# A change to a kernel

A Trainium2 kernel in Tile. Each change is traced through the code before it is run; then its result is given, and at the end why.

## The inputs

From the reference program:

~~~python
D_MODEL = 2048
BATCH = 1
SEQ = 512
DEPTH = 1
MIX_WIDTH = D_MODEL
ATTN_WIDTH = MIX_WIDTH // 2
DELTA_WIDTH = MIX_WIDTH - ATTN_WIDTH
ATTN_HEAD_DIM = 64
N_ATTN_HEADS = ATTN_WIDTH // ATTN_HEAD_DIM
N_KV_HEADS = N_ATTN_HEADS // 4
GQA_GROUP = N_ATTN_HEADS // N_KV_HEADS
WINDOW = 128
ATTN_BLOCK = 128
NEG_INF = -1e30
N_BUCKETS = 32
MAX_DISTANCE = 128
DELTA_HEAD_DIM = 128
N_DELTA_HEADS = DELTA_WIDTH // DELTA_HEAD_DIM
CONV_WIDTH = 4
CHUNK = 64
D_FF = 4 * D_MODEL
DN_ALPHA = (2.0 * DEPTH) ** 0.25
DN_BETA = (8.0 * DEPTH) ** -0.25
LN_EPS = 1e-5
RMS_EPS = 1e-6
COL_ATTN_Q = N_ATTN_HEADS * ATTN_HEAD_DIM
COL_ATTN_KV = N_KV_HEADS * ATTN_HEAD_DIM
COL_DELTA_QKV = 3 * DELTA_WIDTH
COL_DELTA_SCALAR = N_DELTA_HEADS
COL_DELTA_Z = DELTA_WIDTH
N_IN_COLS = COL_ATTN_Q + 2 * COL_ATTN_KV + COL_DELTA_QKV + 2 * COL_DELTA_SCALAR + COL_DELTA_Z
kernel_name = "hymba_swa_sink_gdn_deepnorm"
_drawn_inputs = setup_inputs
def setup_inputs(seed: int = 0) -> dict:
    key = jax.random.key(seed)
    ks = jax.random.split(key, 16)
    f32 = jnp.float32
    x = jax.random.normal(ks[0], (BATCH, SEQ, D_MODEL), f32)
    w_in = jax.random.normal(ks[1], (DEPTH, D_MODEL, N_IN_COLS), f32) * D_MODEL ** -0.5
    conv_w = jax.random.normal(ks[2], (DEPTH, CONV_WIDTH, 1, COL_DELTA_QKV), f32) * CONV_WIDTH ** -0.5
    a_log = jnp.log(jax.random.uniform(ks[3], (DEPTH, N_DELTA_HEADS), f32, 1.0, 16.0))
    dt = jnp.exp(jax.random.uniform(ks[4], (DEPTH, N_DELTA_HEADS), f32, math.log(1e-3), math.log(1e-1)))
    dt_bias = dt + jnp.log(-jnp.expm1(-dt))
    delta_norm_w = 1.0 + 0.02 * jax.random.normal(ks[5], (DEPTH, DELTA_HEAD_DIM), f32)
    attn_sinks = 0.5 * jax.random.normal(ks[6], (DEPTH, N_ATTN_HEADS), f32)
    rel_bias = 0.5 * jax.random.normal(ks[7], (N_BUCKETS, N_ATTN_HEADS), f32)
    w_o = jax.random.normal(ks[8], (DEPTH, MIX_WIDTH, D_MODEL), f32) * (MIX_WIDTH ** -0.5 * DN_BETA)
    ln1_g = 1.0 + 0.02 * jax.random.normal(ks[9], (DEPTH, D_MODEL), f32)
    ln1_b = 0.02 * jax.random.normal(ks[10], (DEPTH, D_MODEL), f32)
    w_up = jax.random.normal(ks[11], (DEPTH, D_MODEL, D_FF), f32) * D_MODEL ** -0.5
    w_down = jax.random.normal(ks[12], (DEPTH, D_FF, D_MODEL), f32) * (D_FF ** -0.5 * DN_BETA)
    ln2_g = 1.0 + 0.02 * jax.random.normal(ks[13], (DEPTH, D_MODEL), f32)
    ln2_b = 0.02 * jax.random.normal(ks[14], (DEPTH, D_MODEL), f32)
    return {"x": x, "w_in": w_in, "conv_w": conv_w, "a_log": a_log, "dt_bias": dt_bias,
            "delta_norm_w": delta_norm_w, "attn_sinks": attn_sinks, "rel_bias": rel_bias,
            "w_o": w_o, "ln1_g": ln1_g, "ln1_b": ln1_b, "w_up": w_up, "w_down": w_down,
            "ln2_g": ln2_g, "ln2_b": ln2_b}
def setup_inputs(seed=0):
    import zlib
    import numpy as np
    out = dict(_drawn_inputs(seed))
    spreads = {}
    factors = {'delta_norm_w': 8.0,
     'attn_sinks': 32.018,
     'ln1_g': 2.673,
     'ln1_b': 2.728,
     'ln2_g': 7.702,
     'ln2_b': 7.738,
     'rel_bias': 4.371}
    for name, (base, spread) in spreads.items():
        noise = np.random.default_rng([zlib.crc32(name.encode()), seed]).standard_normal(out[name].shape)
        drawn = base * np.exp(spread * noise) if base else spread * noise
        out[name] = __import__('jax').numpy.asarray(drawn.astype(out[name].dtype))
    for name, factor in factors.items():
        out[name] = (out[name] * factor).astype(out[name].dtype)
    return out
~~~

## The kernel

This version passes the check below. Parts that the changes do not touch are left out, as marked.

~~~python
import math
from collections import deque
from contextlib import ExitStack
import concourse.bass as bass
import concourse.tile as tile
from concourse import mybir
from concourse._compat import with_exitstack
F32 = mybir.dt.float32
F32R = mybir.dt.float32r
I32 = mybir.dt.int32
AF = mybir.ActivationFunctionType
ALU = mybir.AluOpType
PSUM = bass.MemoryType.PSUM
DRAM = bass.MemoryType.DRAM
P = 128
S = 512
D = 2048
KT = D // P
TT = S // P
NH = 16
HD = 64
NKV = 4
NDH = 8
FF = 8192
ALPHA = 2.0 ** 0.25
RMS_EPS = 1e-6
LN_EPS = 1e-5
QCOL = 0
KCOL = 1024
VCOL = 1280
DQCOL = 1536
DKCOL = 2560
DVCOL = 3584
ABCOL = 4608
ZCOL = 4624
LEVS = (4, 5)
BS = 16
REP = 384
NREP = 32
FIRST = (0, 3, 4, 2, 1, 5, 6)
ORDER = (0, 3, 4, 6, 2, 1, 5)
PAIR = {0: ("a", (0, 0, 1)), 3: ("e", (0, 0, 1)), 4: ("f", (1, 1, 1)), 6: ("f", (0, 1, 1)),
        2: ("a", (0, 1, -1)), 1: ("a", (1, 1, -1)), 5: ("a", (1, 0, 1))}
LONE = {0: ("a", (0, 0, 1)), 1: ("d", (1, 1, -1)), 2: ("a", (1, 0, 1), (1, 1, -1), (0, 1, -1)),
        3: ("e", (0, 0, 1)), 4: ("f", (1, 1, 1)), 5: ("d", (1, 0, 1)), 6: ("f", (0, 1, 1))}
FINISH = ("AAAA", "AAAA", "AAAA", "ABDD")
@with_exitstack
def hymba_layer(ctx: ExitStack, tc: tile.TileContext, i, out, dbg=None):
    nc = tc.nc
    x, w_in, w_o, w_up, w_down = i["x"], i["w_in"], i["w_o"], i["w_up"], i["w_down"]
    const = ctx.enter_context(tc.tile_pool(name="const", bufs=1))
    small = ctx.enter_context(tc.tile_pool(name="small", bufs=2))
    mm = ctx.enter_context(tc.tile_pool(name="mm", bufs=4, space=PSUM))
    aux = ctx.enter_context(tc.tile_pool(name="aux", bufs=4, space=PSUM))
    dram = ctx.enter_context(tc.tile_pool(name="dram", bufs=1, space=DRAM))
    actp = ctx.enter_context(tc.tile_pool(name="actp", bufs=8))
    fp = None
    def slot(pool):
        return pool.tile([P, 2048], F32R, tag="F" if pool is fp else "slot", name="slot")
    def halves(t):
        return t.rearrange("p (a k s) -> p a k s", a=2, k=2)
    def op_view(t):
        return t.rearrange("p (a k s) -> p a k s", a=2, k=4)
    def act_tiles():
        hs, ls = [], []
        for _ in range(8):
            v = halves(slot(actp))
            hs += [v[:, 0, 0, :], v[:, 0, 1, :]]
            ls += [v[:, 1, 0, :], v[:, 1, 1, :]]
        return hs, ls
    xH, xL = act_tiles()
    resp = ctx.enter_context(tc.tile_pool(name="resp", bufs=1, side="right"))
    mix = resp.tile([P, KT, S], F32, name="mix")
    y = mix.rearrange("p k s -> p (k s)").rearrange("p (t d) -> p t d", t=TT)
    wp = ctx.enter_context(tc.tile_pool(name="wp", bufs=2, side="right"))
    def bank(name):
        return aux.tile([P, 512], F32, tag="aux", name=name)
    def mmbank(name):
        return mm.tile([P, 512], F32, tag="mm", name=name)
    def v3(ap):
        return ap.rearrange("p (t c) -> p t c", t=TT)
    def mul3(ps, wh, wl, xh, xl, start, stop, more=False):
        for a, b, first, last in ((wh, xh, start, False), (wh, xl, False, False), (wl, xh, False, stop)):
            nc.tensor.matmul(ps, a, b, start=first, stop=last, skip_group_check=more)
    def split(hi, lo, src):
        nc.scalar.activation(hi, src, AF.Copy)
        nc.vector.tensor_tensor(out=lo, in0=src, in1=hi.bitcast(F32), op=ALU.subtract)
    class Stream:
        def __init__(self, pool, raws, cuts):
            kinds = ("raw", "T", "W")
            self.loads, self.free, self.live = ({k: deque() for k in kinds} for _ in range(3))
            self.ops, self.ready = deque(), deque()
            self.raws, self.last, self.n_cut, self.n_op = {}, {}, 0, 0
            self.cut_free, self.used, self.kept = deque(), [], None
            self.base = pool.tile([P, raws, 1024], F32, name="raws", bufs=1)
            self.free["raw"].extend(self.base[:, j, :] for j in range(raws))
            self.n_raw = raws
            self.room(pool.tile([P, cuts, 2048], F32R, name="cuts", bufs=1))
        def room(self, t):
            self.cut_free.extend(t[:, j, :] for j in range(t.shape[1]))
        def block(self, *srcs, tag="raw", gate=0):
            key = len(self.last)
            self.last[key] = None
            self.loads[tag].append((key, srcs, gate))
            return key
        def add(self, keys, make=None, dst=None, then=None):
            for k in keys:
                self.last[k] = self.n_op
            self.ops.append((keys, make, dst, then))
            self.n_op += 1
        def load(self, tag):
            live, loads, free = self.live[tag], self.loads[tag], self.free[tag]
            while live and self.last[live[0][0]] < self.n_cut:
                free.append(live.popleft()[1])
            if not loads or loads[0][2] > self.n_cut:
                return False
            other = self.loads[{"raw": "W", "W": "raw"}.get(tag, tag)]
            ahead = bool(other) and other[0][0] < loads[0][0]
            if tag == "raw" and ahead:
                return False
            if not free:
                raw, pairs = self.free["raw"], self.free["W"]
                if tag == "W" and not ahead and len(raw) == self.n_raw:
                    raw.clear()
                    free.extend(self.base[:, j:j + 2, :] for j in range(0, self.n_raw, 2))
                elif tag == "raw":
                    pair = next((t for t in pairs if t is not self.kept), None)
                    if pair is not None:
                        self.free["W"] = deque(t for t in pairs if t is not pair)
                        free.extend(pair[:, j, :] for j in range(2))
            if not free:
                return False
            key, srcs, _ = loads.popleft()
            tok = free.popleft()
            if tag == "W":
                raw = tok
                nc.sync.dma_start(raw, srcs[0])
            else:
                a = srcs[0].shape[1]
                raw = tok.rearrange("p (a b) -> p a b", a=a)
                n = 1024 // a // len(srcs)
                for j, src in enumerate(srcs):
                    nc.sync.dma_start(raw[:, :, j * n:(j + 1) * n], src)
            self.raws[key] = raw
            live.append((key, tok))
            return True
        def cut(self):
            if not self.ops:
                return False
            keys, make, dst, then = self.ops[0]
            if any(k not in self.raws for k in keys) or (dst is None and not self.cut_free):
                return False
            self.ops.popleft()
            src = [self.raws[k] for k in keys]
            src = make(*src) if make else src[0]
            tok = None
            if callable(dst):
                dst = dst()
            if dst is None:
                tok = self.cut_free.popleft()
                if len(src.shape) == 4:
                    v = tok.rearrange("p (h k n c) -> p h k n c", h=2, k=2, n=2)
                    split(v[:, 0], v[:, 1], src)
                    v = tok.rearrange("p (h k c) -> p h k c", h=2, k=2)
                else:
                    v = tok.rearrange("p (h a b) -> p h a b", h=2, a=src.shape[1])
                    split(v[:, 0], v[:, 1], src)
                dst = v[:, 0], v[:, 1]
            else:
                split(*dst, src)
            if then:
                what, nxt_ = then
                to = src
                if len(src.shape) == 4:
                    to, nxt_, kh = self.raws[keys[0]], *nxt_
                    to = to[:, :, kh * 512:(kh + 1) * 512]
                    nxt_ = nxt_[:, :, kh * 512:(kh + 1) * 512]
                if what == "add":
                    nc.gpsimd.dma_start(to, nxt_, accum_op=ALU.add)
                else:
                    nc.sync.dma_start(to, nxt_)
            self.ready.append((*dst, tok))
            self.n_cut += 1
            return True
        def pump(self):
            while self.load("raw") or self.load("T") or self.load("W") or self.cut():
                pass
        def get(self, n=1):
            self.cut_free.extend(t for t in self.used if t is not None)
            self.used = []
            out = []
            for _ in range(n):
                self.pump()
                hi, lo, tok = self.ready.popleft()
                self.used.append(tok)
                out.append((hi, lo))
            self.pump()
            return out if n > 1 else out[0]
    def rows_cols(src, r0, c0, n_rows, n_cols):
        return src[r0:r0 + n_rows, c0:c0 + n_cols].rearrange("(k p) c -> p k c", p=P)
    ws = Stream(wp, 4, 2)
    def rsqrt(yy, xx, n):
        iv = small.tile([P, n], I32, tag=f"rs_i{n}", name="rs_i")
        nc.vector.tensor_scalar(out=iv, in0=xx.bitcast(I32), scalar1=1, scalar2=None,
                                op0=ALU.logical_shift_right)
        nc.vector.tensor_scalar(out=iv, in0=iv, scalar1=-1, scalar2=0x5F3759DF,
                                op0=ALU.mult, op1=ALU.add)
        t = small.tile([P, n], F32, tag=f"rs_t{n}", name="rs_t")
        cur = iv.bitcast(F32)
        for _ in range(3):
            nc.vector.scalar_tensor_tensor(out=t, in0=cur, scalar=-0.5, in1=cur,
                                           op0=ALU.mult, op1=ALU.mult)
            nc.vector.tensor_tensor(out=t, in0=t, in1=xx, op=ALU.mult)
            nc.vector.scalar_tensor_tensor(out=yy, in0=t, scalar=1.5, in1=cur,
                                           op0=ALU.add, op1=ALU.mult)
            cur = yy
    fronts, chains = deque(), deque()
    def tick():
        for q in (fronts, chains):
            while q:
                try:
                    next(q[0])
                    break
                except StopIteration:
                    q.popleft()
    eye = const.tile([P, P], F32, name="eye")
    nc.sync.dma_start(eye, i["eye"])
    ident = eye
    pca = ExitStack()
    consta = pca.enter_context(tc.tile_pool(name="consta", bufs=1))
    xld = ExitStack()
    xlp = xld.enter_context(tc.tile_pool(name="xlp", bufs=4))
    xr = x.rearrange("(t p) d -> p t d", p=P)
    xcs = {}
    def load_x(c):
        xc = xlp.tile([P, TT, 256], F32, tag="xc", name="xc")
        nc.sync.dma_start(xc, xr[:, :, c * 256:(c + 1) * 256])
        xcs[c] = xc
    def x_tile(kt):
        xc = xcs[kt // 2]
        k0 = (kt % 2) * P
        ps = bank("ps_xt")
        for t in range(TT):
            nc.tensor.transpose(ps[:, t * P:(t + 1) * P], xc[:, t, k0:k0 + P], ident)
        split(xH[kt], xL[kt], ps)
# ... lines 246 to 252 left out
    def proj(before=None, ticks=1):
        pss = [mmbank(f"pj{f}") for f in range(2)]
        for u in range(4):
            for k in range(4):
                kt = u * 4 + k
                if before is not None:
                    before(kt)
                if k == 0:
                    hi, lo = ws.get()
                for f in range(2):
                    fs = slice(f * P, (f + 1) * P)
                    mul3(pss[f], hi[:, k, fs], lo[:, k, fs], xH[kt], xL[kt],
                         kt == 0, kt == KT - 1)
                for _ in range(ticks):
                    tick()
        return pss
    load_x(0)
    ws.load("raw")
    load_x(1)
    load_x(2)
    rep = dram.tile([NH, (NREP + 1) * REP], F32, name="rep")
    rel = xlp.tile([33, NH], F32, tag="rel", name="rel", bufs=1)
    hot = xlp.tile([33, REP], F32, tag="hot", name="hot", bufs=1)
    def load_bias():
        nc.sync.dma_start(rel[0:32, :], i["rel"])
        nc.sync.dma_start(hot, i["hot"])
        nc.vector.tensor_scalar(out=rel[0:32, :], in0=rel[0:32, :], scalar1=-1.0, scalar2=None,
                                op0=ALU.mult)
        nc.vector.memset(rel[32:33, :], 1e30)
    def make_bias():
        ps = bank("ps_vec")
        nc.tensor.matmul(ps[0:NH, 0:REP], rel, hot, start=True, stop=True)
        vec = xlp.tile([NH, REP], F32, tag="vec", name="vec", bufs=1)
        nc.vector.tensor_copy(vec, ps[0:NH, 0:REP])
        nc.gpsimd.dma_start(rep.rearrange("h (r m) -> h r m", m=REP)[:, 0:NREP, :],
                            vec.unsqueeze(1).broadcast_to([NH, NREP, REP]))
    def load_bias_of(dst, h):
        for q0 in range(0, P, NREP):
            o = P - 1 - q0
            src = rep[h, o:o + NREP * (REP - 1)].rearrange("(q m) -> q m", m=REP - 1)
            nc.gpsimd.dma_start(dst[q0:q0 + NREP, :], src[:, 0:256])
    def first_x(kt):
        if kt == 0:
            for k in range(3):
                x_tile(k)
        if kt % 2 == 0 and kt // 2 + 3 < 8:
            load_x(kt // 2 + 3)
        if kt + 3 < KT:
            x_tile(kt + 3)
        if kt == 8:
            load_bias()
        if kt == 12:
            make_bias()
# ... lines 306 to 308 left out
    cvp = cv.enter_context(tc.tile_pool(name="cvp", bufs=2))
    pat = ExitStack()
    at = pat.enter_context(tc.tile_pool(name="at", bufs=2))
    kd = at.tile([P, NKV, S], F32, name="kd", bufs=1)
    vt = at.tile([P, TT, 2, P], F32, name="vt", bufs=1)
    for f in range(2):
        nc.scalar.activation(kd[0:64, 2 * f, :], kps[f][0:64, :], AF.Copy)
        nc.scalar.activation(kd[64:128, 2 * f + 1, :], kps[f][64:128, :], AF.Copy)
        nc.gpsimd.dma_start(kd[64:128, 2 * f, :], kd[0:64, 2 * f, :])
        nc.gpsimd.dma_start(kd[0:64, 2 * f + 1, :], kd[64:128, 2 * f + 1, :])
    cst = consta.tile([P, 6, P], F32, name="cst")
    nc.sync.dma_start(cst, i["cst"])
    triu, negm = cst[:, 0, :], cst[:, 1, :]
    lev = {l: cst[:, 2 + n, :] for n, l in enumerate(LEVS)}
    eyes = cst[0:64, 4:6, :].rearrange("p a b -> p (a b)").rearrange("p (i c) -> p i c", i=BS)
    ones = consta.tile([P, P], F32, name="ones")
    nc.vector.memset(ones, 1.0)
    convw = consta.tile([P, 24, 4], F32, name="convw")
    nc.sync.dma_start(convw, i["conv"])
    lnT = const.tile([P, 2, KT], F32, name="lnT")
    nc.sync.dma_start(lnT, i["ln1T"])
    dnw = consta.tile([P, 1], F32, name="dnw")
    nc.sync.dma_start(dnw, i["dnw"])
    nc.vector.tensor_scalar(out=dnw, in0=dnw, scalar1=0.5, scalar2=None, op0=ALU.mult)
    rows = consta.tile([P, 3, 16], F32, name="rows")
    nc.sync.dma_start(rows, i["rows"].partition_broadcast(P))
    sink, dtb, alog = rows[:, 0, :], rows[:, 1, 0:8], rows[:, 2, 0:8]
    nsink = consta.tile([P, NH], F32, name="nsink")
    nc.vector.tensor_scalar(out=nsink, in0=sink, scalar1=-1.0, scalar2=None, op0=ALU.mult)
    negA = consta.tile([P, 8], F32, name="negA")
    nc.scalar.activation(negA, alog, AF.Exp)
    nc.vector.tensor_scalar(out=negA, in0=negA, scalar1=-1.0, scalar2=None, op0=ALU.mult)
    beta = consta.tile([P, TT, 8], F32, name="beta")
    G_c = consta.tile([P, TT, 8], F32, name="G_c")
    eG = consta.tile([P, TT, 8], F32, name="eG")
    eL = consta.tile([P, TT, 8], F32, name="eL")
    eD = consta.tile([P, TT, 8], F32, name="eD")
    grow = dram.tile([TT * 8, P], F32, name="grow")
    def ab_front():
        wab = at.tile([P, KT, 16], F32, tag="pT", name="wab")
        nc.sync.dma_start(wab, w_in[:, ABCOL:ABCOL + 16].rearrange("(k p) c -> p k c", p=P))
        whl = at.tile([P, KT, 2, 16], F32R, tag="pT", name="whl")
        split(whl[:, :, 0, :], whl[:, :, 1, :], wab)
# ... lines 352 to 357 left out
        abT = at.tile([32, S], F32, tag="vf", name="abT")
# ... lines 359 to 363 left out
        ab = at.tile([P, TT, 16], F32, name="ab", bufs=1)
# ... lines 365 to 370 left out
        def stile(name):
            return at.tile([P, TT, 8], F32, tag="s_" + name, name=name, bufs=1)
# ... lines 373 to 375 left out
        ey = stile("ey")
        nc.vector.scalar_tensor_tensor(out=ey, in0=xa, scalar=-1.0, in1=xa, op0=ALU.mult, op1=ALU.min)
        nc.scalar.activation(ey, ey, AF.Exp)
        yield
# ... lines 380 to 397 left out
        gflat = g_c.rearrange("p t h -> p (t h)")
        nc.tensor.matmul(psG[:, 0:32], triu, gflat, start=True, stop=True)
        nc.tensor.matmul(psG[:, 32:64], ones, gflat, start=True, stop=True)
        gfl = G_c.rearrange("p t h -> p (t h)")
        nc.vector.tensor_copy(gfl, psG[:, 0:32])
# ... lines 403 to 410 left out
        gT = at.tile([32, P], F32, name="gT", bufs=1)
        nc.vector.tensor_copy(gT, psr[0:32, 0:P])
        nc.gpsimd.dma_start(grow, gT)
        yield
    fronts.append(ab_front())
    vps = proj()
    def v_front(vps):
        vfs = []
        for f in range(2):
            vf = at.tile([P, S], F32, tag="vf", name="vf")
# ... lines 421 to 430 left out
    def attend(f, ps_q):
        e = f // 2
        vf_, vh = e // 2, (e % 2) * 64
        qT = at.tile([P, S], F32, tag="qT", name="qT")
        nc.scalar.activation(qT, ps_q, AF.Copy, scale=-0.125)
        nmax, ssum, esk, lg, pT, bias = ([None] * 2 for _ in range(6))
        for a in range(2):
            h = 2 * f + a
            bias[a] = at.tile([P, 256], F32, tag="bias", name="bias")
            load_bias_of(bias[a], h)
            nmax[a] = small.tile([P, TT], F32, tag="nmax", name="nmax")
            ssum[a] = small.tile([P, TT], F32, tag="ssum", name="ssum")
            esk[a] = small.tile([P, TT], F32, tag="esk", name="esk")
            lg[a] = at.tile([P, TT, 256], F32, tag="lg", name="lg")
            pT[a] = at.tile([P, TT, 2, P], F32, tag="pT", name="pT")
# ... lines 446 to 515 left out
    ch = pd.enter_context(tc.tile_pool(name="ch", bufs=2))
    H2 = range(2)
    tri = dram.tile([2, P, TT * P], F32, name="tri")
    inv = dram.tile([2, P, TT * P], F32, name="inv")
    def diagonal(m, a, t):
        v = m[a, 0, t * P:t * P + 1]
        return bass.AP(v.tensor, v.offset, [[BS * TT * P + BS, P // BS], [TT * P, BS], [1, BS]])
    def t2(tag, name, bufs=None):
        return ch.tile([P, TT, P], F32, tag=tag, name=name, bufs=bufs)
    def conv_silu2(ps, wi, tag, bufs):
        acc = cvp.tile([P, S], F32, tag="acc", name="acc")
        nc.scalar.activation(acc, ps, AF.Copy, scale=convw[:, wi, 3:4])
        for j in (1, 2, 3):
            nc.vector.scalar_tensor_tensor(
                out=acc[:, j:], in0=ps[:, :S - j], scalar=convw[:, wi, 3 - j:4 - j],
                in1=acc[:, j:], op0=ALU.mult, op1=ALU.add)
        th = cvp.tile([P, S], F32, tag="th", name="th")
        nc.scalar.activation(th, acc, AF.Tanh, scale=0.5)
        s2 = cvp.tile([P, S], F32, tag=tag, name="s2", bufs=bufs)
        nc.vector.scalar_tensor_tensor(out=s2, in0=th, scalar=1.0, in1=acc, op0=ALU.add, op1=ALU.mult)
        return s2
    def transposed(src, name):
        ps = bank(name)
        for t in range(TT):
            nc.tensor.transpose(ps[:, t * P:(t + 1) * P], src[:, t * P:(t + 1) * P], ident)
        return ps
    def sumsq(acc, src):
        for t in range(TT):
            jk = ch.tile([P, P], F32, tag="jk", name="jk")
            nc.scalar.activation(jk, src[:, t, :], AF.Square, accum_out=acc[:, t:t + 1])
    def col(t, a, c):
        return c[:, t, a:a + 1]
    def front(role, st, pss, pr):
# ... lines 549 to 568 left out
        if role == 1:
            ssk = st["ss"][:, 1, :, :].rearrange("p a t -> p (a t)")
            nc.vector.tensor_scalar(out=ssk, in0=ssk, scalar1=4 * RMS_EPS, scalar2=None, op0=ALU.add)
            rk = small.tile([P, 2, TT], F32, tag="rk", name="rk")
            rkf = rk.rearrange("p a t -> p (a t)")
            rsqrt(rkf, ssk, 8)
            ink = small.tile([P, 2, TT], F32, tag="ink", name="ink")
# ... lines 576 to 579 left out
            c1 = small.tile([P, TT, 2], F32, tag="c1", name="c1")
            c2 = small.tile([P, TT, 2], F32, tag="c2", name="c2")
            n1 = small.tile([P, TT, 2], F32, tag="n1", name="n1")
            n2 = small.tile([P, TT, 2], F32, tag="n2", name="n2")
# ... lines 584 to 591 left out
    def delta(pr, st):
        heads = [2 * pr, 2 * pr + 1]
        qT, kT, _ = st["s2"]
# ... lines 595 to 629 left out
        def masked(a, l):
            bl = t2("bl", "bl", 2)
            nc.gpsimd.tensor_tensor(out=bl, in0=B[a], in1=lev[l].unsqueeze(1).broadcast_to([P, TT, P]),
                                    op=ALU.mult)
            return bl
# ... lines 635 to 638 left out
        Nb = ch.tile([2 * TT * nb_, BS, BS], F32, tag="Nb", name="Nb", bufs=1)
        X = ch.tile([2 * TT * nb_, BS, BS], F32, tag="X", name="X", bufs=1)
# ... lines 641 to 648 left out
        for j in range(BS - 1):
            n, k = BS - 1 - j, j + 1
            d = ch.tile([2 * TT * nb_, n, k], F32, tag="dX", name="dX", bufs=1)
# ... lines 652 to 672 left out
        for l in LEVS:
            s = 1 << l
            nb = P // (2 * s)
            Z = [None] * 2
            for a in H2:
# ... lines 678 to 682 left out
                Z[a] = ch.tile([P, TT, 64], F32, tag="Z", name="Z")
# ... lines 684 to 700 left out
        Z = [None] * 2
        for a in H2:
# ... lines 703 to 710 left out
            Z[a] = ch.tile([P, TT, 64], F32, tag="Z", name="Z")
# ... lines 712 to 721 left out
        so = small.tile([P, 2, TT], F32, tag="so", name="so")
        o_sb = [t2("B", "o_sb") for _ in H2]
        St = [ch.tile([P, P], F32, tag="St", name="St") for _ in H2]
        for t in range(TT):
            tok = slice(t * P, (t + 1) * P)
            pss, R = [None] * 2, [None] * 2
            for a in H2:
# ... lines 729 to 734 left out
                R[a] = ch.tile([P, P], F32, tag="R", name="R")
# ... lines 736 to 741 left out
            for a in H2:
                nc.tensor.matmul(pss[a][:, 256:384], DT[a][:, t, :], R[a], start=True, stop=True)
                v1[a] = ch.tile([P, P], F32, tag="v1", name="v1")
                nc.scalar.activation(v1[a], pss[a][:, 256:384], AF.Copy, scale=col(t, a, n1 if t else c1))
                if t < TT - 1:
                    v2[a] = ch.tile([P, P], F32, tag="v2", name="v2")
# ... lines 748 to 774 left out
        ro = small.tile([P, 2, TT], F32, tag="ro", name="ro")
# ... lines 776 to 790 left out
    for pr in range(4):
        st = {"s2": [None] * 3, "K": [None] * 2, "V": [None] * 2,
              "ss": small.tile([P, 2, 2, TT], F32, tag="ss", name="ss")}
# ... lines 794 to 801 left out
        def temp():
            t = temps[-1]
            return [t[:, j].rearrange("p (k c) -> p k c", k=4) for j in range(2)]
        def plus(name, p, q, out=None):
            if out is None:
                out = temp()[("t1", "t2").index(name)]
            eng = nc.gpsimd if name in pool else nc.vector
            eng.tensor_tensor(out=out, in0=p, in1=q, op=ALU.add)
            t_[name] = out
            return out
        def make_t3(w22, w12, w11):
            plus("t1", w12, w11)
            return plus("t3", w22, w12, out=w12)
        def block(i_, j):
            return ws.block(blk(i_, j))
        def t2(w):
            return plus("t2", w, t_["t1"])
        def t4(w):
            return plus("t4", w, t_["t2"], out=t_["t2"])
# ... lines 821 to 839 left out
    CHAIN = {0: ("add", (0, 1)), 4: ("add", (1, 1)), 2: ("add", (1, 0)), 3: ("load", (1, 1)), 6: ("add", (0, 1))}
    def chained_pair(blks, gate=0):
        keys = [(ws.block(b(0, 0)), ws.block(b(1, 0), tag="T", gate=gate)) for b in blks]
        for m in ORDER:
            for (kx, ky), b in zip(keys, blks):
                then = CHAIN.get(m)
                ws.add([ky if m in (3, 6, 1) else kx], then=then and (then[0], b(*then[1])))
    def chained_wide(g, j):
        v = w_down.rearrange("r (c b) p e -> r b p c e", b=2)
        def both(i_, n):
            return v[2 * g + i_, n, :, j:j + 2, :]
        kx, ky = ws.block(both(0, 0), tag="W"), ws.block(both(1, 0), tag="W")
        for m in ORDER:
            for kh in range(2):
                then = CHAIN.get(m)
                ws.add([ky if m in (3, 6, 1) else kx],
                       lambda t, kh=kh: t.rearrange("p n (k c) -> p k n c", k=4)[:, 2 * kh:2 * kh + 2],
                       then=then and (then[0], (both(*then[1]), kh)))
    def up_block(kk, c):
        return lambda i_, j: w_up[kk + 2 * i_, 2 * c + j].rearrange("p (k c) -> p k c", k=4)
    def down_block(g, j):
        return lambda i_, n: w_down[2 * g + i_, 2 * j + n].rearrange("p (k c) -> p k c", k=4)
# ... lines 862 to 864 left out
    for pr in range(4):
# ... lines 866 to 869 left out
        for a in H2:
            kt = 8 + 2 * pr + a
            th = cvp.tile([P, S], F32, tag="th", name="th")
            nc.scalar.activation(th, zps[a], AF.Tanh, scale=0.5)
            zs = cvp.tile([P, S], F32, tag="acc", name="zs")
# ... lines 875 to 881 left out
    tq = ctx.enter_context(tc.tile_pool(name="tq", bufs=1))
    tqt = tq.tile([P, 2, 1024], F32, tag="T", name="tqt")
    temps.append(tqt)
    ws.free["T"].extend(tqt[:, j, :] for j in range(2))
    fp = ctx.enter_context(tc.tile_pool(name="fp", bufs=1))
    sb1 = ctx.enter_context(tc.tile_pool(name="sb1", bufs=2))
    sb2s = ExitStack()
    sb2 = sb2s.enter_context(tc.tile_pool(name="sb2", bufs=4))
    xts = ExitStack()
    xt = xts.enter_context(tc.tile_pool(name="xt", bufs=2, side="right"))
# ... lines 892 to 894 left out
    st1 = const.tile([P, TT, 4, 6], F32, name="st1")
    mv1 = const.tile([P, TT, 2], F32, name="mv1")
    rs1 = const.tile([P, TT], F32, name="rs1")
    epst = const.tile([P, 1], F32, name="epst")
    nc.vector.memset(epst, LN_EPS)
    def norm_stats(st, mv, rs, t):
        nc.vector.bn_aggr(out=mv[:, t, :], in_=st[:, t, :, :].rearrange("p n s -> p (n s)"))
        ve = small.tile([P, 1], F32, tag="ve", name="ve")
        sd = small.tile([P, 1], F32, tag="sd", name="sd")
        tn = small.tile([P, 1], F32, tag="tn", name="tn")
        r = rs[:, t:t + 1]
        nc.scalar.activation(sd, mv[:, t, 1:2], AF.Sqrt, bias=epst)
        nc.vector.tensor_scalar(out=ve, in0=mv[:, t, 1:2], scalar1=LN_EPS, scalar2=-0.5,
                                op0=ALU.add, op1=ALU.mult)
        nc.vector.reciprocal(out=sd, in_=sd)
        nc.vector.scalar_tensor_tensor(out=tn, in0=sd, scalar=ve, in1=sd, op0=ALU.mult, op1=ALU.mult)
        nc.vector.scalar_tensor_tensor(out=r, in0=tn, scalar=1.5, in1=sd, op0=ALU.add, op1=ALU.mult)
    def sub(eng, dst, p, q, op=ALU.subtract):
        eng.tensor_tensor(out=dst, in0=p, in1=q, op=op)
    xs = [[None] * 7, [None] * 7]
    a1s = {}
    def x1_half(s_, half, banks):
        kk, h = divmod(s_, 2)
        if half == 0:
            if h == 0:
                a1s[kk] = fp.tile([P, 2, 2, 2, 256], F32, tag="F", name="a1")
            dst = a1s[kk][:, h]
        else:
            dst = xt.tile([P, 2, 2, 256], F32, tag="a2", name="a2")
        for kh in range(2):
# ... lines 925 to 940 left out
    def x1_cuts(s_, ops):
        kk, h = divmod(s_, 2)
        for m, src in ops:
            nc.scalar.activation(xs[kk][m][:, 0, 2 * h:2 * h + 2, :], src, AF.Copy)
        for m, src in ops:
            hi, lo = [xs[kk][m][:, a_, 2 * h:2 * h + 2, :] for a_ in range(2)]
            nc.vector.tensor_tensor(out=lo, in0=src, in1=hi.bitcast(F32), op=ALU.subtract)
    def x1_a1(s_, banks):
        d = x1_half(s_, 0, banks)
        x1_cuts(s_, [(0, d[:, 0]), (3, d[:, 1])])
    def x1_a2(s_, banks):
# ... lines 952 to 954 left out
        s1 = fp.tile([P, 2, 256], F32, tag="U", name="s1", bufs=2)
        s2 = fp.tile([P, 2, 256], F32, tag="U", name="s2", bufs=2)
        eng = nc.gpsimd if kk else nc.vector
        sub(eng, s1, a21, a22)
        sub(eng, s2, s1, a11)
# ... lines 960 to 963 left out
    def x1_first():
        for m in (0, 3):
            xs[0][m] = op_view(slot(sb1))
        for s_ in range(2):
            x1_a1(s_, lambda: bank("ps_x1"))
    mH, mL = act_tiles()
    for kt in range(KT):
        split(mH[kt], mL[kt], mix[:, kt, :])
    nc.sync.dma_start(y, x.rearrange("(t p) d -> p t d", p=P))
    for n in range(4):
        ns = slice(n * 512, (n + 1) * 512)
        pss = [mmbank(f"po{t}") for t in range(TT)]
        def part(t, kt, hi, lo):
            tok = slice(t * P, (t + 1) * P)
            mul3(pss[t], mH[kt][:, tok], mL[kt][:, tok], hi, lo, kt == 0, kt == KT - 1)
        def evac(t):
            nc.vector.scalar_tensor_tensor(out=y[:, t, ns], in0=y[:, t, ns], scalar=ALPHA,
                                           in1=pss[t], op0=ALU.mult, op1=ALU.add)
            nc.vector.bn_stats(out=st1[:, t, n, :], in_=y[:, t, ns])
        for u in range(8 if n < 3 else 4):
            hi, lo = ws.get()
            for t in range(TT):
                for k in range(2):
                    part(t, u * 2 + k, hi[:, k, :], lo[:, k, :])
        if n < 3:
            for t in range(TT):
                evac(t)
            if n == 0:
                sq0 = small.tile([P, 1], F32, tag="sd", name="sq0")
                nc.scalar.activation(sq0, st1[:, 0, 0, 2:3], AF.Sqrt)
            continue
        for u in range(4):
            ws.get()
        for t in range(TT):
            for k in range(8):
# ... lines 999 to 1003 left out
            if t < TT - 1:
                nmr = small.tile([P, 1], F32, tag="nmr", name="nmr")
# ... lines 1006 to 1014 left out
    NCH = FF // 512
    ND = FF // 1024
    st2 = const.tile([P, TT, 4, 6], F32, name="st2")
    mv2 = const.tile([P, TT, 2], F32, name="mv2")
    rs2 = const.tile([P, TT], F32, name="rs2")
    hd = dram.tile([NCH, P, 4 * S], F32, name="hd")
    n_bank = [0]
    def nb():
        n_bank[0] += 1
        return mmbank("b") if n_bank[0] % 2 else bank("b")
# ... lines 1025 to 1030 left out
    for g in range(ND):
        for j in (0, 2):
            if g < ND - 1 or j == 0:
                chained_wide(g, j)
            else:
                summed_set(down_block(g, j))
    def residual():
        for n in range(4):
            ns = slice(n * 512, (n + 1) * 512)
            gb = []
            for k in range(2):
                g = fp.tile([P, S], F32, tag="U", name="g", bufs=2)
                nc.sync.dma_start(g, i["ln"][k:k + 1, ns].partition_broadcast(P))
                gb.append(g)
            for _ in range(7):
                yield
            for g in gb:
                tc.keep_in_program_order(nc.scalar.activation(g, g, AF.Copy, scale=ALPHA))
            yield
            for t in range(TT):
                for g, op in zip(gb, (ALU.mult, ALU.add)):
                    tc.keep_in_program_order(
                        nc.vector.tensor_tensor(out=y[:, t, ns], in0=y[:, t, ns], in1=g, op=op))
                    yield
    def up(c, banks, before=None):
        for kk in range(2):
            for n, m in enumerate(FIRST if c == 0 and kk == 0 else range(7)):
                if before is not None:
                    before(kk, n)
                hi, lo = ws.get()
                op = xs[kk][m]
                for f in range(2):
                    for k in range(4):
                        fs = slice(f * P, (f + 1) * P)
                        first, last = kk == 0 and f == 0 and k == 0, kk == 1 and f == 1 and k == 3
                        mul3(banks(m)[:, f * 256:(f + 1) * 256], hi[:, k, fs], lo[:, k, fs],
                             op[:, 0, k, :], op[:, 1, k, :], first, last)
                if kk == 1:
                    up_evac(c, m, banks)
    def bank_set():
        got = {}
        def b(m):
            if m not in got:
                got[m] = nb()
            return got[m]
        return b
    hold = {}
    def quarter(row, col):
        if not hold:
            hold["F"] = fp.tile([P, 4, S], F32, tag="F", name="F")
        return (slice(None), slice(2 * col, 2 * col + 2), slice(row * 256, (row + 1) * 256))
    def up_done(c, row, col):
        q = quarter(row, col)
        v = hold["F"][q]
        nc.scalar.activation(v, v, AF.Relu)
        nc.scalar.activation(v, v, AF.Square)
        nc.sync.dma_start(hd[c].rearrange("p (f s) -> p f s", f=4)[q], v)
    def up_evac(c, m, banks):
        def b(k):
            return banks(k).rearrange("p (f s) -> p f s", f=2)
        f11, f21, f12, f22 = (hold["F"][quarter(*q)] if hold or quarter(0, 0) else None
                              for q in ((0, 0), (1, 0), (0, 1), (1, 1)))
        if m == 0:
            hold["U"] = fp.tile([P, 2, 256], F32, tag="U", name="U", bufs=2)
        U = hold["U"]
        if m == 0:
            nc.scalar.activation(f11, b(0), AF.Copy)
        elif m == 2:
            sub(nc.vector, U, f11, b(2), ALU.add)
            sub(nc.vector, f21, U, b(1), ALU.add)
        elif m == 3:
            sub(nc.vector, f11, f11, b(3), ALU.add)
            up_done(c, 0, 0)
        elif m == 4:
            sub(nc.vector, U, b(4), U)
            sub(nc.vector, f22, U, b(1))
            up_done(c, 1, 1)
        elif m == 5:
            sub(nc.vector, f21, f21, b(5), ALU.add)
            up_done(c, 1, 0)
        elif m == 6:
            sub(nc.vector, f12, U, b(6), ALU.add)
            up_done(c, 0, 1)
    def up_pair(c, before):
        banks = [{}, {}]
        for m in ORDER:
            key, (row, col, sign) = PAIR[m]
            for kk in range(2):
                hi, lo = ws.get()
                before()
                first = key not in banks[kk]
                if first:
                    banks[kk][key] = nb()
                ps, op = banks[kk][key], xs[kk][m]
                for f in range(2):
                    for k in range(4):
                        fs = slice(f * P, (f + 1) * P)
                        mul3(ps[:, f * 256:(f + 1) * 256], hi[:, k, fs], lo[:, k, fs],
                             op[:, 0, k, :], op[:, 1, k, :], first and f == 0 and k == 0,
                             f == 1 and k == 3, more=not first)
                v, b = hold["F"][quarter(row, col)], ps.rearrange("p (f s) -> p f s", f=2)
                if kk == 0 and m in (0, 4, 6, 5):
                    nc.scalar.activation(v, b, AF.Copy)
                else:
                    sub(nc.vector, v, v, b, ALU.add if sign > 0 else ALU.subtract)
                if kk == 1 and m in (3, 2, 1, 5):
                    up_done(c, row, col)
# ... lines 1138 to 1142 left out
    banks0 = [nb() for _ in range(8)]
    todo = deque([lambda s_=s_, f=f: f(s_, lambda: banks0[7]) for f in (x1_a1, x1_a2) for s_ in (2, 3)])
    def first_up(kk, n):
        if kk == 0 and n == 2:
            order = deque(banks0[m] for m in (1, 5, 6, 7))
            for s_ in range(2):
                x1_a2(s_, order.popleft)
        elif kk == 0 and n > 2 and todo:
            todo.popleft()()
    fp2s = {}
    free, sums = deque(), []
    def free_slot():
        tok = free.popleft()
        return tok, slot(tok) if tok in (sb1, actp) else tok
    def quads(f0, f1):
        return f0[:, :, 0:256], f0[:, :, 256:512], f1[:, :, 0:256], f1[:, :, 256:512]
    class Rows:
        def __init__(self, g):
            self.f = []
            for k in range(2):
                f = fp2s["p"].tile([P, 4, S], F32, tag="F", name="hf", bufs=2)
                nc.sync.dma_start(f.rearrange("p f s -> p (f s)"), hd[2 * g + k])
                self.f.append(f)
            self.ops, self.toks, self.g = {}, {}, g
        def cut(self, m, src):
            tok, v = free_slot()
            v = op_view(v)
            split(v[:, 0], v[:, 1], src)
            self.ops[m] = v
            self.toks[m] = tok
        def sum(self, n, p, q, op=ALU.subtract):
            out = sums[0][:, n]
            sub(nc.vector, out, p, q, op)
            return out
        def make(self):
            a11, a21, a12, a22 = quads(*self.f)
            m = ORDER[len(self.ops)]
            if m == 0:
                self.s1 = self.sum(0, a21, a22)
                self.cut(0, a11)
            elif m == 3:
                self.s2 = self.sum(1, self.s1, a11)
                self.cut(3, a12)
            elif m == 4:
                self.cut(4, self.s1)
                self.s1 = self.sum(0, self.s2, a12, ALU.add)
            elif m == 6:
                self.cut(6, self.s1)
                self.s1 = self.sum(0, a11, a21)
            else:
                self.cut(m, {2: self.s2, 1: self.s1, 5: a22}[m])
    nxt = []
    def last_up(kk, n):
        if kk == 1 and n == 0:
            sb2s.close()
            p = fp2s["p"] = ctx.enter_context(tc.tile_pool(name="fp2", bufs=1))
            ws.room(p.tile([P, 1, 2048], F32R, name="cut4"))
            ws.free["W"].append(p.tile([P, 2, 1024], F32, name="pair"))
            sums.append(slot(sb1).bitcast(F32).rearrange("p (a k s) -> p a k s", a=2, k=4))
            free.extend([sb1] + [actp] * 8)
            nxt.append(Rows(0))
        elif kk == 1 and n >= 1:
            nxt[0].make()
    rest = residual()
    for c in range(NCH):
        if c == 0:
            up(c, lambda m: banks0[m], first_up)
            xts.close()
            tq2 = ctx.enter_context(tc.tile_pool(name="tq2", bufs=1, side="right"))
            ws.room(tq2.tile([P, 1, 2048], F32R, name="cut3"))
        elif c == NCH - 1:
            up(c, bank_set(), last_up)
        else:
            up_pair(c, lambda: next(rest, None) if c >= 2 else None)
    def down(j, w, order, table, rows, after):
        banks = {}
        yj = y[:, :, j * 512:(j + w) * 512].rearrange("p t (n c) -> p t n c", n=w)
        for m in order:
            key, *outs = table[m]
            first = key not in banks
            if first:
                banks[key] = [nb() for _ in range(w)]
            op = rows.ops[m]
            for kh in range(w):
                hi, lo = ws.get()
                for t in range(2):
                    tok = slice(t * P, (t + 1) * P)
                    ps, o = (banks[key][t], 0) if w == 2 else (banks[key][0], t * 256)
                    for k in range(4 // w):
                        kk = kh * 2 + k
                        mul3(ps[:, o:o + w * 256], op[:, 0, kk, tok], op[:, 1, kk, tok], hi[:, k, :], lo[:, k, :],
                             first and kk == 0 and o == 0, kk == 3 and (w == 2 or t == 1), more=not first)
                    if w == 2 and kh:
                        for row, col, sign in outs:
                            v = yj[:, 2 * row + t, :, col * 256:(col + 1) * 256]
                            sub(nc.vector, v, v, ps.rearrange("p (n c) -> p n c", n=2),
                                ALU.add if sign > 0 else ALU.subtract)
            if w == 1:
                for row, col, sign in outs:
                    v = yj[:, 2 * row:2 * row + 2, 0, col * 256:(col + 1) * 256]
                    sub(nc.vector, v, v, ps.rearrange("p (t c) -> p t c", t=2),
                        ALU.add if sign > 0 else ALU.subtract)
            after(m)
    rows = nxt[0]
    while len(rows.ops) < 7:
        rows.make()
    F2 = hold["F"].rearrange("p f s -> p (f s)")
    ws.kept = F2.rearrange("p (n c) -> p n c", n=2)
    ws.free["W"].append(ws.kept)
    temps.append(ws.kept)
    free.append(tq.tile([P, 2048], F32R, tag="T", name="slot"))
    steps = {(0, 4), (0, 2), (0, 5), (2, 0), (2, 3), (2, 4), (2, 6)}
    for g in range(ND - 1):
        new = Rows(g + 1)
        def after(m):
            if j == 2:
                free.append(rows.toks[m])
            if (j, m) in steps:
                new.make()
        for j in (0, 2):
            down(j, 2, ORDER, PAIR, rows, after)
        rows = new
    rows.cut(7, rows.f[0][:, :, 256:512])
    resident = []
    def res_slot():
        if free:
            t = free_slot()[1]
        else:
            t = fp2s["p"].tile([P, 2048], F32R, tag="F", name="wres", bufs=2)
        v = t.rearrange("p (a k c) -> p a k c", a=2, k=2)
        resident.append(v)
        return v[:, 0], v[:, 1]
    for u in range(4):
        k0 = (u % 2) * 2
        ws.add([ws.block(*(w_down[2 * ND - 2 + u // 2, 6 + n].rearrange("p (k c) -> p k c", k=4)[:, k0:k0 + 2, :]
                           for n in range(2)))], dst=res_slot)
    for j0, w, order, table in ((0, 2, ORDER, PAIR), (2, 1, range(7), LONE)):
        down(j0, w, order, table, rows, lambda m: None)
        for j in range(j0, j0 + w):
            for t in range(TT):
# ... lines 1283 to 1285 left out
    for n in range(4):
        nc.sync.dma_start(g2[n], i["ln"][2:4, n * 512:(n + 1) * 512].partition_broadcast(P))
    ov = out.rearrange("b (t p) d -> (b p) t d", p=P)
    def finish(t):
        nmr = small.tile([P, 1], F32, tag="nmr", name="nmr")
        nc.vector.scalar_tensor_tensor(out=nmr, in0=mv2[:, t, 0:1], scalar=-1.0,
                                       in1=rs2[:, t:t + 1], op0=ALU.mult, op1=ALU.mult)
        for n in range(4):
# ... lines 1294 to 1301 left out
            else:
                nc.scalar.activation(yt, yt, AF.Identity, scale=rs2[:, t:t + 1], bias=nmr)
                nc.vector.tensor_tensor(out=yt, in0=yt, in1=g, op=ALU.mult)
                (nc.gpsimd if way == "A" else nc.vector).tensor_tensor(out=yt, in0=yt, in1=b, op=ALU.add)
            nc.sync.dma_start(ov[:, t, ns], yt)
    for _ in range(4):
        ws.get()
    for t in range(TT):
        o = (t % 2) * P
        ps = nb()
        for k in range(8):
            v = rows.ops[((0, 3), (7, 5))[t // 2][k // 4]]
            w = resident[k // 2]
            mul3(ps, v[:, 0, k % 4, o:o + P], v[:, 1, k % 4, o:o + P], w[:, 0, k % 2, :], w[:, 1, k % 2, :],
# ... lines 1316 to 1321 left out
def _shape_constants():
# ... lines 1323 to 1329 left out
    e = np.tile(np.eye(BS).reshape(1, 2, P), (P, 1, 1))
# ... lines 1331 to 1333 left out
    for m in range(REP):
        n = 255 - m
        if 0 <= n < 128:
            b = n
            if n >= 16:
                b = 16 + int(np.float32(np.log(np.float32(n) / np.float32(16))) / np.float32(math.log(8.0))
                             * np.float32(16))
                b = min(b, 31)
            hot[b, m] = 1.0
        else:
            hot[32, m] = 1.0
    return cst, hot
def _blocks(w):
    r, c = w.shape
    return w.reshape(r // 512, 4, P, c // 256, 256).transpose(0, 3, 2, 1, 4).reshape(r // 512, c // 256, P, 1024)
def _arrays(a):
    import numpy as np
    cst, hot = _shape_constants()
    rows = np.zeros((3, 16), np.float32)
    rows[0] = a["attn_sinks"][0]
    rows[1, :8] = a["dt_bias"][0]
    rows[2, :8] = a["a_log"][0]
    d = {
        "x": a["x"][0], "w_in": a["w_in"][0], "w_o": a["w_o"][0],
# ... lines 1358 to 1360 left out
        "dnw": a["delta_norm_w"][0].reshape(P, 1),
        "rows": rows, "rel": a["rel_bias"], "hot": hot, "cst": cst, "eye": np.eye(P, dtype=np.float32),
        "ln": np.stack([a["ln1_g"][0], a["ln1_b"][0], a["ln2_g"][0], a["ln2_b"][0]]),
    }
    return {k: np.ascontiguousarray(v) for k, v in d.items()}
def kernel(**inputs):
# ... lines 1367 to 1372 left out
    for k, v in arrays.items():
        feed[f"in_{k}_dram"] = v
        aps[k] = nc.dram_tensor(f"in_{k}_dram", v.shape, mybir.dt.from_np(v.dtype), kind="ExternalInput").ap()
    out = nc.dram_tensor("out_0_dram", (1, S, D), F32, kind="ExternalOutput").ap()
# ... lines 1377 to 1381 left out
~~~

## The check

Each version is built for the chip and then run in the instruction-level simulator with its race detector on. The run must end, and the outputs must be finite and agree with the reference within bounds. A version can fail by a data race, a semaphore race, a deadlock, NaN or inf, wrong values, a read of memory that it has not written, or a refusal by the build. The simulator fills memory that was never written with NaN and refuses most reads of bytes that still belong to an earlier tile. Tile gives a tile its slot at its first write; tiles of one tag take their slots in the order in which the code first writes them, while other ready work may be reordered; a deadlock over slots is found when the kernel is built. The race detector takes semaphore waits and drains, with what follows from them, as order. Queue order serves between TensorE's matmuls and transposes, except in the row-tile case below; on another engine it does not order a compute instruction's write after an earlier compute instruction's read, whatever the distance. It also counts as data races, when nothing orders them, two engines on one PSUM bank and 32-partition quadrant, reads included; two matmuls from different row tiles of one tiling mode into one bank and quadrant; and two Pool instructions in which different Q7 cores both read or both write the same 16 partitions, the cores being counted from each operand's start partition. A wait on an engine's compute instruction covers its earlier compute instructions. Most reads of SBUF or PSUM bytes last written under another tensor's name are refused, padding included.

## Change 1, to the kernel above

~~~diff
--- before.py
+++ after.py
@@ -177,6 +177,8 @@
                     nxt_ = nxt_[:, :, kh * 512:(kh + 1) * 512]
                 if what == "add":
                     nc.gpsimd.dma_start(to, nxt_, accum_op=ALU.add)
+                elif len(src.shape) == 4:
+                    nc.gpsimd.dma_start(to, nxt_)
                 else:
                     nc.sync.dma_start(to, nxt_)
             self.ready.append((*dst, tok))
@@ -185,16 +187,18 @@
         def pump(self):
             while self.load("raw") or self.load("T") or self.load("W") or self.cut():
                 pass
-        def get(self, n=1):
+        def get(self, n=1, pump=True):
             self.cut_free.extend(t for t in self.used if t is not None)
             self.used = []
             out = []
             for _ in range(n):
-                self.pump()
+                if pump or not self.ready:
+                    self.pump()
                 hi, lo, tok = self.ready.popleft()
                 self.used.append(tok)
                 out.append((hi, lo))
-            self.pump()
+            if pump:
+                self.pump()
             return out if n > 1 else out[0]
     def rows_cols(src, r0, c0, n_rows, n_cols):
         return src[r0:r0 + n_rows, c0:c0 + n_cols].rearrange("(k p) c -> p k c", p=P)
@@ -1159,11 +1163,16 @@
     class Rows:
         def __init__(self, g):
             self.f = []
+            self.pieces = deque()
             for k in range(2):
                 f = fp2s["p"].tile([P, 4, S], F32, tag="F", name="hf", bufs=2)
-                nc.sync.dma_start(f.rearrange("p f s -> p (f s)"), hd[2 * g + k])
                 self.f.append(f)
+                self.pieces.extend((f, k, a) for a in range(4))
             self.ops, self.toks, self.g = {}, {}, g
+        def load(self, n):
+            for _ in range(min(n, len(self.pieces))):
+                f, k, a = self.pieces.popleft()
+                nc.sync.dma_start(f[:, a, :], hd[2 * self.g + k][:, a * S:(a + 1) * S])
         def cut(self, m, src):
             tok, v = free_slot()
             v = op_view(v)
@@ -1201,6 +1210,7 @@
             sums.append(slot(sb1).bitcast(F32).rearrange("p (a k s) -> p a k s", a=2, k=4))
             free.extend([sb1] + [actp] * 8)
             nxt.append(Rows(0))
+            nxt[0].load(8)
         elif kk == 1 and n >= 1:
             nxt[0].make()
     rest = residual()
@@ -1214,7 +1224,7 @@
             up(c, bank_set(), last_up)
         else:
             up_pair(c, lambda: next(rest, None) if c >= 2 else None)
-    def down(j, w, order, table, rows, after):
+    def down(j, w, order, table, rows, after, beside=None):
         banks = {}
         yj = y[:, :, j * 512:(j + w) * 512].rearrange("p t (n c) -> p t n c", n=w)
         for m in order:
@@ -1224,7 +1234,9 @@
                 banks[key] = [nb() for _ in range(w)]
             op = rows.ops[m]
             for kh in range(w):
-                hi, lo = ws.get()
+                hi, lo = ws.get(pump=kh == 0)
+                if beside:
+                    beside(m, kh)
                 for t in range(2):
                     tok = slice(t * P, (t + 1) * P)
                     ps, o = (banks[key][t], 0) if w == 2 else (banks[key][0], t * 256)
@@ -1237,6 +1249,8 @@
                             v = yj[:, 2 * row + t, :, col * 256:(col + 1) * 256]
                             sub(nc.vector, v, v, ps.rearrange("p (n c) -> p n c", n=2),
                                 ALU.add if sign > 0 else ALU.subtract)
+                if kh:
+                    ws.pump()
             if w == 1:
                 for row, col, sign in outs:
                     v = yj[:, 2 * row:2 * row + 2, 0, col * 256:(col + 1) * 256]
@@ -1251,16 +1265,21 @@
     ws.free["W"].append(ws.kept)
     temps.append(ws.kept)
     free.append(tq.tile([P, 2048], F32R, tag="T", name="slot"))
-    steps = {(0, 4), (0, 2), (0, 5), (2, 0), (2, 3), (2, 4), (2, 6)}
+    steps = {(0, 6): 1, (0, 5): 1, (2, 0): 1, (2, 3): 1, (2, 6): 1, (2, 5): 2}
+    steps0 = {(0, 5): 1, (2, 0): 1, (2, 3): 1, (2, 6): 2, (2, 5): 2}
     for g in range(ND - 1):
         new = Rows(g + 1)
+        def beside(m, kh):
+            if g or j or ORDER.index(m) >= 3:
+                new.load(2)
+            if kh == 0:
+                for _ in range((steps if g else steps0).get((j, m), 0)):
+                    new.make()
         def after(m):
             if j == 2:
                 free.append(rows.toks[m])
-            if (j, m) in steps:
-                new.make()
         for j in (0, 2):
-            down(j, 2, ORDER, PAIR, rows, after)
+            down(j, 2, ORDER, PAIR, rows, after, beside)
         rows = new
     rows.cut(7, rows.f[0][:, :, 256:512])
     resident = []
~~~

### Trace

1. Hunks in order.
- `cut`: a chained "load" whose `src` is 4-D (only `chained_wide`) moves from `nc.sync` to `nc.gpsimd`. It touches half of a W raw buffer.
- `get`: gains `pump=True`; with False it pumps only if `ready` is empty.
- `Rows.__init__`/`Rows.load`: the whole-tile read of `hd[2g+k]` becomes eight pieces `f[:, a, :]`, issued on request. Tag "F" of pool fp2, bufs=2.
- `last_up`: `nxt[0].load(8)`.
- `down`: `beside` callback, `get(pump=kh == 0)`, and `ws.pump()` after kh=1.
- Main loop: `steps`, `steps0`, and `make` called before the matmuls of m instead of after. It touches the `free` tokens, `sums[0]` and the slots of actp/sb1/tq.

2. Chained load on the Pool queue. `to` is `raws[keys[0]][:, :, kh*512:(kh+1)*512]`, [128, 2, 512] F32 in SBUF; `nxt_` is the same cut of a `w_down` block, F32 in DRAM. There is no cast, transpose or PSUM, so a DMA issued from GpSimd is legal; `accum_op` DMAs of the same shape already run there.
Can it land while the split still reads, or beside an accumulate? For m=3 the split of `ky`, half kh, reads exactly columns kh*512 onward: the lambda takes k = 2kh, 2kh+1 of 256 columns. The DMA follows it in the code, so Tile records a write-after-read edge on that tile. The next access to those bytes is the m=6 split of `ky` and then its "add", each carrying a dependency on the load's completion. The other half is disjoint. The Trainium skill warns that two DMAs of one queue are not ordered and that an accumulate needs the earlier DMA's full semaphore; the m=6 split, which reads the loaded bytes, must itself wait for that semaphore, and the add waits for the split. Closed by `split(v[:, 0], v[:, 1], src)` standing between load and add.

3. `get` without pump. In `down` with w=2: kh=0 recycles the used token, pumps, pops, pumps. kh=1 recycles kh=0's token, pumps only if `ready` is empty, and pops; the matmuls follow, then `ws.pump()`.
Can a cut slot be handed out before its matmuls are written? At the trailing pump the current kh=1 token is still in `used`, so only tokens whose matmuls are already in the code sit in `cut_free`. Can `popleft` meet an empty deque? `if pump or not self.ready: self.pump()` covers that, with the recycled token available. For w=1 only kh=0 exists, with a full pump.

4. Does delaying pumps change the data stream? Loads and cuts are popped from deques in fixed order; `load` depends on `n_cut` and the free deques, so a later pump moves emission but not contents. One place depends on time: `temp()` uses `temps[-1]`, the kept buffer, for the last `summed_set` (its lines are partly left out). Those cuts follow every cut of `chained_wide(7, 0)` in `ops`, and the raw split-up skips `self.kept`, so no unread W data is in it. The other is `dst=res_slot`, which pops `free` at cut time; those ops are added only after the loop and after `rows.cut(7, ...)`, so they take what remains there.

5. Row pieces. `pieces` is f0 a=0..3, then f1 a=0..3; each piece is [128, 512] on both sides and the eight cover both tiles.
Is every piece written before the first `make` reads it?
- Rows(0): `load(8)` at kk=1, n=0; the first `make` is at n=1.
- g=0: `beside` loads when j=0 and index ≥ 3: m=6 kh0, kh1, m=2 kh0, kh1, two each, so all eight. The first `make` is `(0, 5)`, two indices later.
- g=1..6: m=0 kh0, kh1, m=3 kh0, kh1 gives eight; the first `make` is `(0, 6)`, the fourth m.
So no unwritten bytes are read. `min(n, len(self.pieces))` stops further calls.

6. Slots of "F" in fp2. Two buffers; Rows(g+1) needs those of Rows(g). Are the old tiles finished in the code by then? Rows(0) is completed by `while len(rows.ops) < 7`; Rows(g) for g ≥ 1 must have seven makes within the previous trip. `steps0`: 1+1+1+2+2 = 7. `steps`: 1+1+1+1+1+2 = 7. Both end at `(2, 5)`, m=5 being the last in ORDER, so the new tiles' first DMA comes after all readers and waits on their release. f0 is written first before f1, matching creation order. After the last trip `rows.cut(7, rows.f[0]...)` reads f0 of Rows(7), which no later Rows replaces, and `wres` comes after that cut. DRAM side: `hd[2g+2]`, `hd[2g+3]` were written by `up_done` through the tracked tile `hd`; no change of names.

7. Tokens in `free`. Start 9 (`[sb1] + [actp] * 8`), minus 7 for Rows(0), plus the tq tile: 3.
g=0: (0,5) → 2; (2,0) → 1, after → 2; (2,3) → 1, after → 2; m=4 after → 3; (2,6) twice → 1, after → 2; m=2 → 3; m=1 → 4; (2,5) twice → 2, after → 3.
g≥1: (0,6) → 2; (0,5) → 1; (2,0) → 0, after → 1; (2,3) → 0, after → 1; m=4 → 2; (2,6) → 1, after → 2; m=2 → 3; m=1 → 4; (2,5) twice → 2, after → 3.
The deque never pops when empty; the minimum is 0 after a pop. Since `make` now runs before `after(m)`, the tight case is g≥1 (2,3): its token is that of m=0, appended by `after(0)` following m=0's last matmul.
After the loop: 3, then 2 after cut 7; four residents take 2 plus 2 `wres`, which fit bufs=2.

8. Can a slot wait form a cycle? Each new operand's first write (the ACT copy in `split`) needs only matmuls that stand earlier in the code; PE never needs a new row before the next g. The tq token is either a slot whose former holder `tqt` has no further T loads, or a tile rewritten after its matmuls. sb1 has two buffers, one held by `sums`, one circulating as a single token. No backward edge appears.

9. `sums[0]` across rows: `s1`, `s2` of Rows(g) are last read by makes m=2 and m=1, at latest in `(2, 5)` of the previous trip; the next Rows' `sum(0, ...)` comes at (0,6) or (0,5). For two makes at one point (g=0, (2,6)): steps m=4 is ops[2], made at (2,0)... correction by counting: (0,5) makes 0, (2,0) makes 3, (2,3) makes 4, (2,6) makes 6 and 2, (2,5) makes 1 and 5. Each overwrites `s1` only after the cut that reads it, and Tile tracks the cross-engine reads.

10. Closures: `beside` reads `g`, `j`, `new` and is called only inside the same trip; the last two `down` calls pass no `beside`. PSUM banks, matmul flags and evacuations are unchanged, and the new code adds no tile.

11. Weighing: no fault was found. The riskiest new access is the piecewise `hf` load into a slot whose old tile is read late; seven makes ending at `(2, 5)` close it. Next is the Pool-issued raw reload, closed by the intervening split. The forecast is that the version passes.

Verdict before the run: it passes the check (chance of passing: 91 in 100).

### Result

The version passed the check. It also gave the right result on a Trainium2 chip.

## Why change 1 passed

A near version read memory that it had not written, or went out of bounds:

~~~text
RuntimeError: Attempt to read data for sbuf tensor hf_14148 (id: 756) accessed memory that's potentially conflicting with
  - hf_13657 (line 1168, id: 748)
~~~

From that version to this one:

~~~diff
--- before.py
+++ after.py
@@ -1271,6 +1271,6 @@
         new = Rows(g + 1)
         def beside(m, kh):
-            if g or j or ORDER.index(m) >= 2:
-                new.load(1)
+            if g or j or ORDER.index(m) >= 3:
+                new.load(2)
             if kh == 0:
                 for _ in range((steps if g else steps0).get((j, m), 0)):
~~~

The change could most easily have broken in the piecewise row load. `make` for m=0 computes `self.s1 = self.sum(0, a21, a22)`, and `quads` spreads each quadrant over all four `a` of a tile. `a22` therefore needs the eighth piece, `f1[:, 3, :]`.

For g ≥ 1 the first make is at `(0, 6)`, kh=0, and `beside` loads before it makes. With `new.load(2)`, m=0 brings four pieces and m=3 the other four, so all eight are written two m's earlier. For g=0, `ORDER.index(m) >= 3` starts at m=6; m=6 and m=2 bring eight before `(0, 5)`.

With `new.load(1)`, m=0, 3 and 4 bring six pieces for g ≥ 1, and m=6 kh=0 the seventh. The make then reads `f1[:, 3, 256:512]`, bytes last written under the earlier `hf` in that slot. The message names exactly such a pair, `hf_14148` against `hf_13657`; that the reader is this `sum` is likely, since no instruction is named. The near version's g=0 count is sound: index 2 to 5 give eight before `(0, 5)`.

The deciding rule, that most reads of bytes last written under another tensor's name are refused, comes from the check and the message. The near version on a chip is not run.

The trace in hindsight. Step 5 decided it: it counted eight pieces before the first make for Rows(0), g=0 and g=1..6, and the near version misses that count by one for g=1..6. Step 9 wrote "steps m=4 is ops[2], made at (2,0)"; in `steps0` it is made at `(2, 3)`, as the same step then corrected. The token counts of step 7 recount correctly, down to 0 and back to 3. Step 4 leans on the left-out lines of `summed_set`, and step 8's "has no further T loads" on queueing lines that are not printed. The pass settles the doubts about slot cycles (when the kernel is built) and the Pool reload (in the simulator), and the right result on the chip agrees.

To carry over. When one whole-tile load is cut into pieces issued on a schedule, count for every loop trip the pieces issued before the first reader, and check which pieces that reader's slices span.
